# A change to a kernel

A Trainium2 kernel in raw Bass. Each change is traced through the code before it is run; then its result is given, and at the end why.

## The inputs

From the reference program:

~~~python
D_MODEL = 1024
BATCH = 1
SEQ = 256
DEPTH = 2
HEAD_DIM = 64
D_MIX = D_MODEL
SSM_WIDTH = D_MIX // 4
SSM_CH = 16
SSM_GROUPS = SSM_WIDTH // SSM_CH
SSM_STATE = 64
ATTN_HEADS = (D_MIX - SSM_WIDTH) // (2 * HEAD_DIM)
MLA_HEADS = ATTN_HEADS
MLA_NOPE = HEAD_DIM
MLA_ROPE = HEAD_DIM // 2
MLA_V = HEAD_DIM
MLA_Q_RANK = 192
MLA_KV_RANK = 128
NSA_HEADS = ATTN_HEADS
NSA_KV_HEADS = 2
NSA_REP = NSA_HEADS // NSA_KV_HEADS
NSA_DIM = HEAD_DIM
CMP_BLOCK = 32
CMP_STRIDE = 16
SEL_BLOCK = 64
SEL_TOPN = 8
WINDOW = 256
REL_BUCKETS = 32
REL_MAX_DIST = 128
XATTN_HEADS = 4
XATTN_DIM = D_MODEL // XATTN_HEADS
MEM_TOKENS = 256
FF_DENSE = 2816
N_EXPERTS = 8
TOP_K = 2
FF_EXPERT = 3584
Q_BLOCK = 128
ROPE_THETA = 10000.0
EPS = 1e-6
NEG_INF = -1e30
FORCE = 1e9
N_DENSE = (DEPTH + 1) // 2
N_MOE = DEPTH // 2
MLA_WIDTH = MLA_HEADS * MLA_V
NSA_WIDTH = NSA_HEADS * NSA_DIM
IN_COLS = sum(IN_SPLITS)
kernel_name = "hymba_s5_mla_nsa_moe_trunk"
~~~

The reference program's inputs, by name, type and shape:

~~~text
x: float32 [1, 256, 1024]
mem: float32 [1, 256, 1024]
w_in: float32 [2, 1024, 1778]
w_out: float32 [2, 1024, 1024]
mix_norm: float32 [2, 1024]
out_norm: float32 [2, 1024]
ssm_a_re: float32 [2, 16, 64]
ssm_a_im: float32 [2, 16, 64]
ssm_b_re: float32 [2, 16, 64, 16]
ssm_b_im: float32 [2, 16, 64, 16]
ssm_c_re: float32 [2, 16, 16, 64]
ssm_c_im: float32 [2, 16, 16, 64]
ssm_d: float32 [2, 256]
ssm_log_dt: float32 [2, 16]
ssm_w_glu: float32 [2, 256, 256]
mla_q_norm: float32 [2, 192]
mla_w_uq: float32 [2, 192, 576]
mla_kv_norm: float32 [2, 128]
mla_w_ukv: float32 [2, 128, 768]
nsa_cmp_pe: float32 [2, 2, 32, 64]
nsa_cmp_w1: float32 [2, 2, 2048, 64]
nsa_cmp_w2: float32 [2, 2, 64, 64]
rel_bias: float32 [32, 6]
xattn_norm: float32 [2, 1024]
mem_norm: float32 [2, 1024]
xattn_wq: float32 [2, 1024, 1024]
xattn_wkv: float32 [2, 1024, 2048]
xattn_wo: float32 [2, 1024, 1024]
ffn_norm: float32 [2, 1024]
dense_w_gate: float32 [1, 1024, 2816]
dense_w_up: float32 [1, 1024, 2816]
dense_w_down: float32 [1, 2816, 1024]
moe_router: float32 [1, 1024, 8]
moe_w_gate: float32 [1, 8, 1024, 3584]
moe_w_up: float32 [1, 8, 1024, 3584]
moe_w_down: float32 [1, 8, 3584, 1024]
final_norm: float32 [1024]
~~~

## The kernel

This version passes the check below. Parts that the changes do not touch are left out, as marked.

~~~python
import math
from contextlib import ExitStack
import concourse.bass as bass
from concourse import mybir
import numpy as np
ALU = mybir.AluOpType
ACT = mybir.ActivationFunctionType
AX = mybir.AxisListType
F32 = mybir.dt.float32
F32R = mybir.dt.float32r
U32 = mybir.dt.uint32
I32 = mybir.dt.int32
P = 128
D = 1024
KD = D // P
T = 256
TT = T // P
L = 2
NH = 6
# ... lines 20 to 27 left out
NE = 8
# ... lines 29 to 31 left out
NEG = -1e30
BUCKETS, MAX_DIST = 32, 128
RING = 6
SLOT = 2048
COMMON = 27
DENSE_CHUNKS = 3 * DENSE_PIECES
MOE_CHUNKS = 3 * MOE_PIECES
LAYER_CHUNKS = COMMON + DENSE_CHUNKS
assert LAYER_CHUNKS % RING == 0 and MOE_CHUNKS % RING == 0
CHUNKS = LAYER_CHUNKS + COMMON + NE * MOE_CHUNKS
MOE_FIRST = LAYER_CHUNKS + COMMON
LP = {}
# ... lines 44 to 46 left out
    LP[_n] = (_at, _w)
    _at += _w
LPW = _at
C_MIX, C_OUT, C_XN, C_MEM, C_FFN = 0, 8, 16, 24, 32
C_ARE, C_AIM, C_LDT, C_D, C_KVN, C_QN, C_PE = 40, 48, 56, 64, 66, 67, 69
# ... lines 52 to 77 left out
MEM_FIRST, MEM_VALUES = 7, 11
# ... lines 79 to 126 left out
MOE_COUNTS = {"onehot": 2, "gathered": NE, "xe": NE, "oh_t": 1, "oh": 1, "silu": NE * MOE_PIECES, "hid": NE * MOE_PIECES,
# ... lines 128 to 134 stand in the diff
    def __getitem__(self, name):
        return self.sems[name]
    def at(self, name, n):
        return self.turn * MOE_COUNTS[name] + n
def trunk(nc, x, mem, weights, lparams, consts, onehot, relb, fgain, out, scratch, routed, expert_out, mem_cols):
    with ExitStack() as ctx:
# ... lines 141 to 144 left out
        def over(name, shape, of, at=0):
            return nc.alloc_sbuf_tensor_at(name, shape, F32R, offset=place[of] + 4 * at)
        def sem(name):
            return ctx.enter_context(nc.semaphore(name))
        ring = sb("ring", [P, RING, SLOT])
        attn = sb("attn", [P, 3 * SLOT])
        h = sb("h", [P, TT, D])
        row = sb("row", [P, TT, D])
        col = sb("col", [P, KD, T])
        memraw = sb("memraw", [P, KD, T])
        btab = sb("btab", [P, NH, T])
        cst = sb("cst", [P, CSW])
        lp = sb("lp", [P, LPW])
# ... lines 158 to 163 left out
        vm = sb("vm", [P, TT, 384])
# ... lines 165 to 169 left out
        kc = attn[:, 3 * NH * T:4 * NH * T].rearrange("p (a b n) -> p a b n", a=2, b=3)
        pt = sb("pt", [P, 2, 512])
        xk = sb("xk", [P, KD, T])
        xv = sb("xv", [P, TT, D])
        small = sb("small", [P, 512])
        cp = sb("cp", [P, 2, 8, 32])
# ... lines 176 to 184 left out
        eight = sb("eight", [P, 16])
# ... lines 186 to 188 left out
        coll = over("coll", [P, KD, T], "xk")
# ... lines 190 to 196 left out
        idx = sb("idx", [P, 8], U32)
        to_slot = sb("to_slot", [P, 4], U32)
        from_slot = sb("from_slot", [P, 4], U32)
        flag = sb("flag", [1, 1], I32)
# ... lines 201 to 206 left out
        ident = cs("ident")
# ... lines 208 to 210 left out
        half = cs("half")
        cols = lpv("cols")
# ... lines 213 to 218 left out
        ct = lpv("ct").rearrange("p (c j n) -> p c j n", c=2, j=8)
# ... lines 220 to 225 left out
        bigf = big[:, :, :, :].rearrange("p a b n -> p (a b n)")
        state = [g[:, 0], g[:, 1]] + [lpv("uq")[:, i * 512:(i + 1) * 512].rearrange("p (c n) -> p c n", c=2) for i in range(2)]
        coluf = colu[:, :, :].rearrange("p k n -> p (k n)")
# ... lines 229 to 234 stand in the diff
        tmpd = w1f[:, 0:1024].rearrange("p (a n) -> p a n", a=4)
# ... lines 236 to 239 left out
        xkf = xk[:, :, :].rearrange("p k n -> p (k n)")
        xvf = xv[:, :, :].rearrange("p k n -> p (k n)")
        xq = big[:, 0, :, :]
        xo = big[:, 1, :, :]
        ss = small[:, 0:8]
        rstd = small[:, 8:16]
# ... lines 246 to 249 left out
        par = small[:, 248:376].rearrange("p (k n) -> p k n", k=16)
# ... lines 251 to 253 left out
        xsum = small[:, 412:420]
# ... lines 255 to 260 stand in the diff
        yb = banks[7]
        landed = [sem(f"landed{i}") for i in range(RING)]
        weights_used = sem("weights_used")
        mem_landed = sem("mem_landed")
        x_landed = sem("x_landed")
        cst_landed = sem("cst_landed")
        bias_landed = sem("bias_landed")
        cols_landed = sem("cols_landed")
        lp_landed = sem("lp_landed")
        next_lp_landed = sem("next_lp_landed")
        s_scr = sem("s_scr")
        s_out = sem("s_out")
        mem_kept = sem("mem_kept")
# ... lines 274 to 284 left out
        rstd_ready = lsem("rstd_ready")
# ... lines 286 to 297 left out
        ftab_ready = lsem("ftab_ready")
        ct_ready = lsem("ct_ready")
# ... lines 300 to 319 left out
        route = sem("route")
        route_pe = sem("route_pe")
        flag_ready = sem("flag_ready")
        moe_sems = {n: sem(f"moe_{n}") for n in MOE_COUNTS}
        moe = [ExpertPass(moe_sems, i) for i in range(2)]
        flag_again = sem("flag_again")
        final_ready = sem("final_ready")
        p_dve, p_act, p_pool, p_pe = sem("p_dve"), sem("p_act"), sem("p_pool"), sem("p_pe")
# ... lines 328 to 334 stand in the diff
            return banks[index(name) % ROT]
# ... lines 336 to 364 left out
        def layer_chunk_upper(act, l, c):
            act.wait_ge(landed[c % RING], 16 * (LAYER_CHUNKS // RING * l + c // RING + 1))
            if c >= 2:
                before = c - 1 if c == MEM_FIRST else c - 2
                act.wait_ge(weights_used, l * LAYER_CHUNKS + RING + before + 1)
            elif l:
                act.wait_ge(weights_used, RING + LAYER_CHUNKS - 2 + c)
            act.activation(upper_slot(c), ring[:, c % RING, :], ACT.Copy).then_inc(wt_upper[l], 1)
        def layer_chunk_lower(dve, l, c):
            dve.wait_ge(wt_upper[l], c + 1)
            dve.tensor_tensor(lower[:, c % RING, :], ring[:, c % RING, :], f32(upper_slot(c)), ALU.subtract).then_inc(wt_split[l], 1)
# ... lines 376 to 389 left out
        def dense_pe(pe, last_rows, last_columns):
# ... lines 391 to 446 left out
            pe.wait_ge(weights_used, RING + LAYER_CHUNKS)
        lg = bigf[:, 3072:3088].rearrange("p (t e) -> p t e", t=TT)
        sel = bigf[:, 3088:3104].rearrange("p (t e) -> p t e", t=TT)
# ... lines 450 to 455 stand in the diff
        router = cs("router")
        iota8 = cs("iota8")
        before = cs("before")
        ones = cs("ones")
        def route_on_pe(pe, last_rows, last_columns):
            for k in range(KD):
# ... lines 462 to 465 left out
                for t in range(TT):
                    ins = pe.matmul(banks[(7, 5)[t]][:, 0:8], col[:, k, t * P:(t + 1) * P], router[:, k * 8:(k + 1) * 8],
# ... lines 468 to 479 stand in the diff
        slot8 = bigf[:, 3200:3216].rearrange("p (t e) -> p t e", t=TT)
        over8 = bigf[:, 3216:3232].rearrange("p (t e) -> p t e", t=TT)
        base8 = bigf[:, 3232:3240]
        choice = bigf[:, 3264:3296].rearrange("p (t c e) -> p t c e", t=TT, c=2)
# ... lines 484 to 491 left out
        def moe_pe(pe, m, used, first):
# ... lines 493 to 518 left out
            def gather_first():
                pe.wait_ge(row_ready[1], 6)
                pe.wait_ge(m["onehot"], m.at("onehot", 1))
                for k in range(KD):
# ... lines 523 to 528 stand in the diff
                pe.wait_ge(m["xe"], m.at("xe", e))
                for k in range(KD):
                    ins = pe.transpose(banks[5 + k // 4][:, (k % 4) * P:(k % 4 + 1) * P], xr[:, buf, k * P:(k + 1) * P], ident)
                ins.then_inc(m["gathered"], 1)
# ... lines 533 to 553 left out
            def expert(e, buf, loads=None):
# ... lines 555 to 564 left out
                if loads is not None:
                    pe.wait_ge(m["xe"], m.at("xe", e + 2))
                    step(1, e, N - 1, buf, 1 - buf, stop=True)
                else:
# ... lines 569 to 576 stand in the diff
                    w = slice(k * 512, (k + 1) * 512)
                    kk = 4 * half + k
# ... lines 579 to 634 left out
        def moe_act(act, m, used, base, land, first, features):
# ... lines 636 to 643 left out
            def copy_units(i, g):
                act.wait_ge(m["htr"], m.at("htr", g + 1))
                act.activation(htu[:, i % 2, 0:256], banks[2][:, 0:256], ACT.Copy).then_inc(m["ht_up"], 1)
            def copy_onehot():
# ... lines 648 to 655 stand in the diff
                act.wait_ge(used, base + chunks)
# ... lines 657 to 702 left out
        def dense_dve(dve, last_half):
# ... lines 704 to 737 left out
            dve.wait_ge(weights_used, RING + LAYER_CHUNKS)
            for t in range(TT):
# ... lines 740 to 787 stand in the diff
                    ins = dve.tensor_scalar(oh[:, t, :], places, rank[:, t, 0:1], sel[:, t, 0:1], ALU.is_equal, ALU.mult)
                ins.then_inc(m["onehot"], 1)
            def gathered(e, buf):
                for k in range(KD):
                    if k % 4 == 0:
# ... lines 793 to 798 stand in the diff
# ... lines 799 to 819 left out
                dve.scalar_tensor_tensor(h[:, t, :], fetched[:, 2 * t + c, :], w, h[:, t, :], ALU.mult, ALU.add).then_inc(m["merged"], 1)
# ... lines 821 to 840 left out
            def add_last():
                dve.wait_ge(m["merged"], m.at("merged", 4))
                for t in range(TT):
                    for nn in range(2):
# ... lines 845 to 847 left out
# ... lines 848 to 858 stand in the diff
            with dve.Fori(0, NE // 2 - 1) as pair:
# ... lines 860 to 865 left out
        def moe_pool(pool, m, tile):
            places = cs("iota")[:, tile * P:(tile + 1) * P]
            n = [0]
            def link(ins):
                n[0] += 1
                ins.then_inc(m["index"], 1)
                pool.wait_ge(m["index"], m.at("index", n[0]))
            def load(e):
                pool.dma_start(xr[:, e % 2, :], routed[e * P:(e + 1) * P, :]).then_inc(m[f"rows{e % 2}"], 16)
# ... lines 875 to 910 left out
            for e in range(NE - 1):
# ... lines 912 to 917 left out
                pool.sem_inc(m["ye_free"], 1)
            for j in range(4):
                pool.indirect_dma_start(fetched[:, j, :], None, expert_out[:, :],
                                        bass.IndirectOffsetOnAxis(ap=from_slot[:, j:j + 1], axis=0)).then_inc(m["fetched"], 16)
# ... lines 922 to 934 stand in the diff
            def load_round(r, first, chunk):
                for s in range(RING):
                    sp.wait_ge(weights_used, r * RING + (first + s + 1))
# ... lines 938 to 951 stand in the diff
            sp.wait_ge(flag_again, 1)
# ... lines 953 to 962 left out
        def _(pe):
# ... lines 964 to 1011 left out
            def tokens_out(stage, c0, x_up, x_lo, parts=range(2)):
                for part in parts:
                    up, lo = split_chunk(c0 + part)
                    for t in range(TT):
# ... lines 1016 to 1023 left out
                            finish(name, ins)
# ... lines 1025 to 1047 stand in the diff
                features_out("u", 0, colr, coll, "h")
# ... lines 1049 to 1055 stand in the diff
                def state_inputs(j):
# ... lines 1057 to 1310 left out
        def _(act):
            A = act.activation
            seq = [0]
            def link(ins):
                seq[0] += 1
                ins.then_inc(act_seq, 1)
                act.wait_ge(act_seq, seq[0])
            def drained(ins):
                ins.then_inc(act_drained[l], 1)
            def scale_rows(n):
                act.wait_ge(rstd_ready[l], n)
                A(row[:, 0, :], h[:, 0, :], ACT.Copy, scale=rstd[:, 0:1]).then_inc(row_ready[l], 1)
            def transposes_upper(l, stage, gain, tiles=range(4), to=colr):
                for i in tiles:
                    wait_tile(act, l, f"{stage}T{i}")
                    for k in range(2):
                        kk = 2 * i + k
# ... lines 1328 to 1355 stand in the diff
                wait_tile(act, l, "zA")
                layer_chunk_upper(act, l, 3)
                drained(A(z[:, :, 0:256], bank("zA")[:, :].rearrange("p (t n) -> p t n", t=2), ACT.Copy))
                wait_tile(act, l, "zB")
                layer_chunk_upper(act, l, 4)
                b = bank("zB")[:, :].rearrange("p (t n) -> p t n", t=2)
# ... lines 1362 to 1370 stand in the diff
                    ins = A(kc[64:128, 0, gi, 0:255], b[:, 1:256], ACT.Copy)
                drained(ins)
                act.wait_ge(rstd_ready[l], 2)
# ... lines 1374 to 1376 left out
                A(z[:, 1, 192:320], z[:, 1, 192:320], ACT.Copy, scale=rstd[:, 5:6]).then_inc(z_ready[l], 1)
                wait_tile(act, l, "vs")
                if l:
                    act.wait_ge(mem_back, 16)
                for k in range(KD):
                    A(colr[:, k, :], memraw[:, k, :], ACT.Copy, scale=cols[:, C_MEM + k:C_MEM + k + 1]).then_inc(mem_upper[l], 1)
                wait_tile(act, l, "cqT")
                A(ql[:, 0, :], bank("cqT")[:, 0:256], ACT.Copy, scale=cols[:, C_QN:C_QN + 1])
                drained(A(ql[0:64, 1, :], bank("cqT")[0:64, 256:512], ACT.Copy, scale=cols[0:64, C_QN + 1:C_QN + 2]))
# ... lines 1386 to 1490 left out
                def rows_and_weights():
# ... lines 1492 to 1498 stand in the diff
                    layer_chunk_upper(act, 1, 0)
# ... lines 1500 to 1512 left out
        def _(dve):
            seq = [0]
            def link(ins):
                seq[0] += 1
                ins.then_inc(dve_seq, 1)
                dve.wait_ge(dve_seq, seq[0])
# ... lines 1519 to 1522 left out
            def tt(out, a, b, op):
                return dve.tensor_tensor(out, a, b, op)
            def squares(src, junk, to):
                return dve.tensor_tensor_reduce(junk, src, src, 1.0, 0.0, ALU.mult, ALU.add, to)
            def mean_eps(a, n, width):
                return dve.tensor_scalar(ss[:, a:a + n], ss[:, a:a + n], 1.0 / width, EPS, ALU.mult, ALU.add)
            def transposes_lower(stage, to, gain, n, tiles=range(4), up=colr):
                for i in tiles:
                    dve.wait_ge(tr_upper[l], n + i + 1)
                    for k in range(2):
                        kk = 2 * i + k
                        ins = dve.scalar_tensor_tensor(to[:, kk, :], bank(f"{stage}T{i}")[:, k * T:(k + 1) * T],
                                                       cols[:, gain + kk:gain + kk + 1], f32(up[:, kk, :]),
                                                       ALU.mult, ALU.subtract)
                    drained(ins)
            def norm_h(junk, l):
                for t in range(TT):
                    if l:
                        dve.wait_ge(ffn_added, 2 * t + 2)
                    ins = squares(h[:, t, :], junk[:, t * D:(t + 1) * D], ss[:, t:t + 1])
                link(ins)
                mean_eps(0, 2, D).then_inc(ss_ready[l], 1)
            def scale_rows(n):
                dve.wait_ge(rstd_ready[l], n)
                dve.tensor_scalar(row[:, 1, :], h[:, 1, :], rstd[:, 1:2], None, ALU.mult).then_inc(row_ready[l], 1)
# ... lines 1548 to 1580 stand in the diff
                magic = 12582912.0
# ... lines 1582 to 1589 left out
                link(dve.tensor_scalar(red, red, 3.1415925, -3.1415925, ALU.min, ALU.max))
# ... lines 1591 to 1596 stand in the diff
                link(tt(den, den, tmp, ALU.add))
# ... lines 1598 to 1607 left out
                link(tt(tmp, nr, li, ALU.mult))
# ... lines 1609 to 1626 stand in the diff
                    squares(z[:, t, 0:192], pt[:, 0, t * 192:(t + 1) * 192], ss[:, 2 + t:3 + t])
# ... lines 1628 to 1634 left out
                def rotate(out, x1, x2, c, s, shape):
# ... lines 1636 to 1642 left out
                    return tt(out[1], a, b, ALU.add)
# ... lines 1644 to 1649 stand in the diff
                b = bank("q0")[:, :].rearrange("p (m n) -> p m n", m=2)
# ... lines 1651 to 1658 left out
                for gi in range(2):
                    b = bank("cv")[gi * 64:(gi + 1) * 64, 0:T]
# ... lines 1661 to 1666 stand in the diff
                    wait_tile(dve, l, f"bu{j}")
                    if j == 0:
                        dve.wait_ge(ftab_ready[l], 1)
# ... lines 1670 to 1891 left out
                def last_half(low):
# ... lines 1893 to 1897 left out
# ... lines 1898 to 1914 stand in the diff
                squares(h[:, t, :], bigf[:, t * D:(t + 1) * D], ss[:, t:t + 1]).then_inc(f_dve, 1)
            dve.wait_ge(f_dve, 2)
            mean_eps(0, 2, D).then_inc(f_dve, 1)
# ... lines 1918 to 1922 left out
        def _(pool):
            seq = [0]
            def link(ins):
                seq[0] += 1
                ins.then_inc(pool_seq, 1)
                pool.wait_ge(pool_seq, seq[0])
            def tt(out, a, b, op):
                return pool.tensor_tensor(out, a, b, op)
# ... lines 1931 to 1944 stand in the diff
                link(pool.tensor_copy(im[:, :, 0:1], par[:, 7, :].unsqueeze(2)))
                def double(m):
                    a, b = (f[:, :, m - 1:m].broadcast_to([P, 8, m]) for f in (re, im))
                    x = gf[:, 0:8 * m].rearrange("p (j n) -> p j n", j=8)
                    y = kTf[:, 512:512 + 8 * m].rearrange("p (j n) -> p j n", j=8)
                    tt(re[:, :, m:2 * m], re[:, :, 0:m], a, ALU.mult)
                    tt(x, im[:, :, 0:m], b, ALU.mult)
                    tt(im[:, :, m:2 * m], re[:, :, 0:m], b, ALU.mult)
                    link(tt(y, im[:, :, 0:m], a, ALU.mult))
                    tt(re[:, :, m:2 * m], re[:, :, m:2 * m], x, ALU.subtract)
# ... lines 1955 to 1964 stand in the diff
# ... lines 1965 to 2004 left out
        at, w = CS[name]
# ... lines 2006 to 2059 left out
        for now, after in zip(flat, flat[1:]):
# ... lines 2061 to 2101 left out
        at, w = LP[name]
# ... lines 2103 to 2107 left out
    for at, name in ((C_MIX, "mix_norm"), (C_OUT, "out_norm"), (C_XN, "xattn_norm"), (C_MEM, "mem_norm"), (C_FFN, "ffn_norm"),
                     (C_ARE, "ssm_a_re"), (C_AIM, "ssm_a_im"), (C_D, "ssm_d"), (C_KVN, "mla_kv_norm")):
# ... lines 2110 to 2128 left out
    ct = np.zeros((P, 2, 8, 32), np.float32)
# ... lines 2130 to 2133 left out
        for i, (bn, cn) in enumerate((("ssm_b_re", "ssm_c_re"), ("ssm_b_im", "ssm_c_im"))):
# ... lines 2135 to 2143 left out
    cst, onehot = constants()
    at, w = CS["router"]
    cst[:, at:at + w] = blocks(a["moe_router"][0]).reshape(P, w)
    relb = np.concatenate([a["rel_bias"], np.full((1, NH), NEG / 8, np.float32)], axis=0)
# ... lines 2148 to 2155 left out
    scratch = nc.dram_tensor("skewed_bias", (NH, P, 384), F32, kind="Internal").ap()
    routed = nc.dram_tensor("routed_rows", ((NE + 4) * P, D), F32, kind="Internal").ap()
    mem_cols = nc.dram_tensor("memory_columns", (P, KD * T), F32, kind="Internal").ap()
# ... lines 2159 to 2162 left out
~~~

## The check

Each version is built for the chip and then run in the instruction-level simulator with its race detector on. The run must end, and the outputs must be finite and agree with the reference within bounds. A version can fail by a data race, a semaphore race, a deadlock, NaN or inf, wrong values, a read of memory that it has not written, or a refusal by the build. The simulator fills memory that was never written with NaN and refuses most reads of bytes that still belong to an earlier tile. The race detector takes semaphore waits and drains, with what follows from them, as order. Queue order serves between TensorE's matmuls and transposes, except in the row-tile case below; on another engine it does not order a compute instruction's write after an earlier compute instruction's read, whatever the distance. It also counts as data races, when nothing orders them, two engines on one PSUM bank and 32-partition quadrant, reads included; two matmuls from different row tiles of one tiling mode into one bank and quadrant; and two Pool instructions in which different Q7 cores both read or both write the same 16 partitions, the cores being counted from each operand's start partition. A wait on an engine's compute instruction covers its earlier compute instructions. Most reads of SBUF or PSUM bytes last written under another tensor's name are refused, padding included.

## Change 1, to the kernel above

~~~diff
--- before.py
+++ after.py
@@ -128,7 +128,7 @@
               "htr": NE * MOE_PIECES, "ht": NE * MOE_PIECES, "ht_up": NE * MOE_PIECES, "y": NE + 1, "scat": 4, "added": 4,
               "upper": NE * MOE_CHUNKS, "split": NE * MOE_CHUNKS, "xe_up": NE * KD, "index": INDEX_STEPS, "sent": 64,
               "rows0": 16 * (NE // 2 - 1), "rows1": 16 * (NE // 2), "stored": 16 * (NE - 1), "ye_free": NE, "fetched": 64,
-              "merged": 4}
+              "merged": 4, "half": 1, "xe_half": 1}
 class ExpertPass:
     def __init__(self, sems, turn):
         self.sems, self.turn = sems, turn
@@ -229,6 +229,10 @@
         kTf = attn[:, NH * T:2 * NH * T]
         gf = g[:, :, :, :].rearrange("p a b n -> p (a b n)")
         memrawf = memraw[:, :, :].rearrange("p k n -> p (k n)")
+        memrows = memrawf.rearrange("p (t n) -> p t n", t=TT)
+        bias = attn[:, 2 * NH * T:2 * NH * T + NH * 384].rearrange("p (h n) -> p h n", h=NH)
+        biasrows = vm[0:33, :, :].rearrange("p t n -> p (t n)")
+        btabf = btab[:, :, :].rearrange("p h n -> p (h n)")
         memrf = memr[:, :, :].rearrange("p k n -> p (k n)")
         colrf = colr[:, :, :].rearrange("p k n -> p (k n)")
         w1f = lpv("w1")
@@ -255,6 +259,9 @@
         xnm = small[:, 420:428]
         xri = small[:, 428:436]
         ssh = small[:, 436:440]
+        top = small[:, 448:464].rearrange("p (t e) -> p t e", t=2)
+        tied = small[:, 464:480]
+        keep = small[:, 480:496]
         xsc = small[:, 440:442]
         banks = [ctx.enter_context(nc.psum_tensor(f"bank{i}", [P, 512], F32)) for i in range(8)]
         ob = [banks[5], banks[6]]
@@ -328,7 +335,6 @@
         f_dve, f_act, f_pool = sem("f_dve"), sem("f_act"), sem("f_pool")
         fg_landed = sem("fg_landed")
         zeroed = sem("zeroed")
-        row_free = sem("row_free")
         def index(name):
             return NAMES.index(name)
         def bank(name):
@@ -450,6 +456,7 @@
         comb = bigf[:, 3104:3120].rearrange("p (t e) -> p t e", t=TT)
         rank = bigf[:, 3120:3136].rearrange("p (t e) -> p t e", t=TT)
         oh1 = bigf[:, 3136:3152].rearrange("p (t e) -> p t e", t=TT)
+        sel16 = bigf[:, 3088:3104]
         cnt = bigf[:, 3152:3160]
         idf = bigf[:, 3160:3168]
         wd = bigf[:, 3168:3176]
@@ -468,12 +475,10 @@
                                     start=(k == 0), stop=(k == KD - 1))
             ins.then_inc(route_pe, 1)
             pe.wait_ge(route, 1)
-            pe.matmul(banks[6][:, 0:8], before, sel[:, 0, :], start=True, stop=True)
-            pe.matmul(banks[6][:, 8:16], before, sel[:, 1, :], start=True, stop=False)
-            pe.matmul(banks[6][:, 8:16], ones, sel[:, 0, :], start=False, stop=True)
-            pe.matmul(banks[6][:, 16:24], ones, sel[:, 0, :], start=True, stop=False)
-            pe.matmul(banks[6][:, 16:24], ones, sel[:, 1, :], start=False, stop=True).then_inc(route_pe, 1)
-            pe.wait_ge(route, 2)
+            pe.matmul(banks[6][:, 0:16], before, sel16, start=True, stop=False, skip_group_check=True)
+            pe.matmul(banks[6][:, 8:16], ones, sel[:, 0, :], start=False, stop=True, skip_group_check=True).then_inc(route_pe, 1)
+            pe.matmul(banks[7][:, 16:24], ones, sel[:, 0, :], start=True, stop=False)
+            pe.matmul(banks[7][:, 16:24], ones, sel[:, 1, :], start=False, stop=True).then_inc(route_pe, 1)
         xr = memraw[:, :, :].rearrange("p (b k) n -> p b (k n)", b=2)
         fetched = lp[:, 128:128 + 4 * D].rearrange("p (j n) -> p j n", j=4)
         fg = lp[:, 128 + 4 * D:128 + 5 * D]
@@ -523,6 +528,8 @@
                     for t in range(TT):
                         ins = pe.matmul(banks[5 + k // 4][:, (k % 4) * P:(k % 4 + 1) * P], row[:, t, k * P:(k + 1) * P], oh[:, t, :],
                                         start=(t == 0), stop=(t == TT - 1))
+                    if k == KD // 2 - 1:
+                        ins.then_inc(m["half"], 1)
                 ins.then_inc(m["gathered"], 1)
             def turn_rows(e, buf, loads):
                 pe.wait_ge(m[f"rows{buf}"], m.at(f"rows{buf}", 16 * loads))
@@ -569,8 +576,11 @@
                     turn(1, N * e + N - 1)
                     down(1, N * e + N - 1, stop=True, final=True)
             gather_first()
-            pe.wait_ge(m["xe"], m.at("xe", 1))
             for half in range(2):
+                if half == 0:
+                    pe.wait_ge(m["xe_half"], m.at("xe_half", 1))
+                else:
+                    pe.wait_ge(m["xe"], m.at("xe", 1))
                 pe.wait_ge(m["split"], m.at("split", half + 1))
                 up, lo = upper[:, third(first + half), :], lower[:, (first + half) % RING, :]
                 for k in range(4):
@@ -648,8 +658,12 @@
                 act.wait_ge(m["oh_t"], m.at("oh_t", 1))
                 act.activation(ohT, banks[7][:, 0:256], ACT.Copy).then_inc(m["oh"], 1)
             def gathered(e, buf):
-                act.wait_ge(m["gathered"], m.at("gathered", e + 1))
+                first_rows = isinstance(e, int) and e == 0
+                if first_rows:
+                    act.wait_ge(m["half"], m.at("half", 1))
                 for k in range(KD):
+                    if k == (KD // 2 if first_rows else 0):
+                        act.wait_ge(m["gathered"], m.at("gathered", e + 1))
                     act.activation(xeu[buf][:, k, :], banks[5 + k // 4][:, (k % 4) * P:(k % 4 + 1) * P], ACT.Copy,
                                    scale=cols[:, C_FFN + k:C_FFN + k + 1]).then_inc(m["xe_up"], 1)
             def expert_rows(e, chunks):
@@ -740,48 +754,51 @@
                 for n in range(2):
                     hs = h[:, t, n * 512:(n + 1) * 512]
                     dve.tensor_tensor(hs, hs, banks[2 * t + n][:, :], ALU.add).then_inc(ffn_added, 1)
-        def route_on_dve(dve):
+        def router_on_dve(dve):
             n = [0]
             def link(ins):
                 n[0] += 1
                 ins.then_inc(ar1, 1)
                 dve.wait_ge(ar1, n[0])
-            dve.wait_ge(route_pe, 1)
-            for t in range(TT):
-                link(dve.tensor_copy(lg[:, t, :], banks[(7, 5)[t]][:, 0:8]))
-            for t in range(TT):
-                for choice in (oh1, sel):
-                    link(dve.max(eight[:, 0:8], lg[:, t, :]))
-                    link(dve.max_index(idx[:, :], eight[:, 0:8], lg[:, t, :]))
-                    if choice is oh1:
-                        dve.tensor_copy(wd[:, 4 + t:5 + t], eight[:, 0:1])
-                    else:
-                        dve.tensor_tensor(wd[:, t:t + 1], eight[:, 0:1], wd[:, 4 + t:5 + t], ALU.subtract)
-                    link(dve.tensor_copy(idf, idx[:, :]))
-                    link(dve.tensor_scalar(choice[:, t, :], iota8, idf[:, 0:1], None, ALU.is_equal))
-                    if choice is oh1:
-                        link(dve.scalar_tensor_tensor(lg[:, t, :], oh1[:, t, :], NEG, lg[:, t, :], ALU.mult, ALU.add))
-            link(dve.tensor_copy(comb, sel))
-            link(dve.tensor_tensor(sel, sel, oh1, ALU.add))
-            dve.tensor_copy(eight[:, 8:9], eight[:, 0:1]).then_inc(route, 1)
-            dve.wait_ge(route_pe, 2)
-            dve.tensor_copy(rank, banks[6][:, 0:16].rearrange("p (t e) -> p t e", t=TT))
-            link(dve.tensor_copy(cnt, banks[6][:, 16:24]))
-            dve.tensor_copy(eight[:, 9:10], cnt[:, 0:1]).then_inc(route, 1)
-            link(dve.tensor_reduce(eight[:, 10:11], cnt, AX.X, ALU.max))
-            dve.tensor_scalar(flag[0:1, 0:1], eight[0:1, 10:11], float(P) + 0.5, None, ALU.is_gt).then_inc(flag_ready, 1)
-            dve.wait_ge(rstd_ready[1], 5)
-            link(dve.tensor_tensor(wd[:, 0:2], wd[:, 0:2], rstd[:, 0:2], ALU.mult))
-            dve.wait_ge(flag_ready, 1)
-            dve.tensor_copy(eight[:, 11:12], eight[:, 10:11]).then_inc(route, 1)
-            dve.wait_ge(route, 4)
-            link(dve.tensor_scalar(wd[:, 2:4], wd[:, 0:2], 1.0, None, ALU.add))
-            link(dve.reciprocal(wd[:, 2:4], wd[:, 2:4]))
-            link(dve.tensor_tensor(wd[:, 0:2], wd[:, 0:2], wd[:, 2:4], ALU.mult))
-            for t in range(TT):
-                link(dve.tensor_scalar(comb[:, t, :], comb[:, t, :], wd[:, t:t + 1], None, ALU.mult))
-                link(dve.scalar_tensor_tensor(comb[:, t, :], oh1[:, t, :], wd[:, 2 + t:3 + t], comb[:, t, :], ALU.mult, ALU.add))
-        def moe_dve(dve, m, tile, first, routing):
+            def first_equal(to, value):
+                link(dve.tensor_tensor(tied.rearrange("p (t e) -> p t e", t=TT), lg, value.broadcast_to([P, TT, 8]), ALU.is_equal))
+                link(dve.tensor_tensor_scan(rank.rearrange("p t e -> p (t e)"), keep, tied, 0.0, ALU.mult, ALU.add))
+                link(dve.scalar_tensor_tensor(to, rank, 1.0, tied.rearrange("p (t e) -> p t e", t=TT), ALU.is_equal, ALU.mult))
+            def choose():
+                link(dve.tensor_scalar(keep.rearrange("p (t e) -> p t e", t=TT), iota8.unsqueeze(1).broadcast_to([P, TT, 8]),
+                                       1.0, None, ALU.min))
+                dve.wait_ge(route_pe, 1)
+                for t in range(TT):
+                    ins = dve.tensor_copy(lg[:, t, :], banks[(7, 5)[t]][:, 0:8])
+                link(ins)
+                for t in range(TT):
+                    ins = dve.max(top[:, t, :], lg[:, t, :])
+                link(ins)
+                first_equal(oh1, top[:, :, 0:1])
+                link(dve.scalar_tensor_tensor(lg, oh1, NEG, lg, ALU.mult, ALU.add))
+                first_equal(comb, top[:, :, 1:2])
+                dve.tensor_tensor(sel, comb, oh1, ALU.add).then_inc(route, 1)
+                dve.wait_ge(route_pe, 2)
+                link(dve.tensor_copy(rank, banks[6][:, 0:16].rearrange("p (t e) -> p t e", t=TT)))
+            def differences():
+                dve.wait_ge(rstd_ready[1], 5)
+                link(dve.tensor_tensor(wd[:, 0:2], top[:, :, 1], top[:, :, 0], ALU.subtract))
+                dve.tensor_tensor(wd[:, 0:2], wd[:, 0:2], rstd[:, 0:2], ALU.mult).then_inc(route, 1)
+                dve.wait_ge(route_pe, 3)
+                link(dve.tensor_copy(cnt, banks[7][:, 16:24]))
+                link(dve.tensor_reduce(eight[:, 10:11], cnt, AX.X, ALU.max))
+                dve.tensor_scalar(flag[0:1, 0:1], eight[0:1, 10:11], float(P) + 0.5, None, ALU.is_gt).then_inc(flag_ready, 1)
+            def shares():
+                dve.wait_ge(flag_ready, 1)
+                dve.wait_ge(route, 3)
+                link(dve.tensor_scalar(wd[:, 2:4], wd[:, 0:2], 1.0, None, ALU.add))
+                link(dve.reciprocal(wd[:, 2:4], wd[:, 2:4]))
+                link(dve.tensor_tensor(wd[:, 0:2], wd[:, 0:2], wd[:, 2:4], ALU.mult))
+                for t in range(TT):
+                    link(dve.tensor_scalar(comb[:, t, :], comb[:, t, :], wd[:, t:t + 1], None, ALU.mult))
+                    link(dve.scalar_tensor_tensor(comb[:, t, :], oh1[:, t, :], wd[:, 2 + t:3 + t], comb[:, t, :], ALU.mult, ALU.add))
+            return choose, differences, shares
+        def moe_dve(dve, m, tile, first, choose, differences, shares):
             places = cs("iota")[:, tile * P:(tile + 1) * P]
             def onehot_first():
                 for t in range(TT):
@@ -793,6 +810,8 @@
                         dve.wait_ge(m["xe_up"], m.at("xe_up", KD * e + k + 4))
                     ins = dve.scalar_tensor_tensor(xel[buf][:, k, :], banks[5 + k // 4][:, (k % 4) * P:(k % 4 + 1) * P],
                                                    cols[:, C_FFN + k:C_FFN + k + 1], f32(xeu[buf][:, k, :]), ALU.mult, ALU.subtract)
+                    if k == KD // 2 - 1 and isinstance(e, int) and e == 0:
+                        ins.then_inc(m["xe_half"], 1)
                 ins.then_inc(m["xe"], 1)
             def low(c, e, n=0):
                 lower_part(dve, first, c, m["upper"], m.at("upper", MOE_CHUNKS * e + c + 1 + n), m["split"])
@@ -848,11 +867,13 @@
                         dve.scalar_tensor_tensor(hs, banks[(5, 6, 7, 2)[q]][:, :], comb[:, t, NE - 1:NE], hs,
                                                  ALU.mult, ALU.add).then_inc(m["added"], 1)
             low(0, 0)
-            routing()
+            choose()
             onehot_first()
+            differences()
             low(1, 0)
+            shares()
+            gathered(0, 0)
             low(2, 0)
-            gathered(0, 0)
             product(0, 0)
             low(3, 0)
             low(4, 0)
@@ -922,13 +943,9 @@
         block = ctx.enter_context(nc.Block())
         @block.sync
         def _(sp):
-            sp.dma_start(row[:, :, :], mem.rearrange("(t p) n -> p t n", p=P)).then_inc(mem_landed, 16)
+            sp.dma_start(h[:, :, :], x.rearrange("(t p) n -> p t n", p=P)).then_inc(x_landed, 16)
             sp.dma_start(cst[:, :], consts).then_inc(cst_landed, 16)
-            sp.dma_start(bigf[0:33, 0:512], onehot).then_inc(bias_landed, 16)
-            sp.dma_start(bigf[0:33, 512:518], relb).then_inc(bias_landed, 16)
-            sp.dma_start(h[:, :, :], x.rearrange("(t p) n -> p t n", p=P)).then_inc(x_landed, 16)
             ncols = LP["cols"][1]
-            sp.dma_start(lp[:, 0:ncols], lparams[0][:, 0:ncols]).then_inc(cols_landed, 16)
             def load(q, chunk):
                 sp.wait_ge(weights_used, q + 1)
                 sp.dma_start(ring[:, q % RING, :], weights[chunk]).then_inc(landed[q % RING], 16)
@@ -938,14 +955,13 @@
                     sp.dma_start(ring[:, (first + s) % RING, :], weights[chunk + r * RING + s]).then_inc(landed[(first + s) % RING], 16)
             for s in range(RING):
                 load(s, s)
+                if s == 1:
+                    sp.dma_start(memrows, mem.rearrange("(t p) n -> p t n", p=P)).then_inc(mem_landed, 16)
+            load(RING, RING)
             sp.dma_start(lp[:, ncols:], lparams[0][:, ncols:]).then_inc(lp_landed, 16)
-            sp.wait_ge(p_dve, 4 + NH)
-            sp.dma_start(scratch[:, :, :].rearrange("h p n -> p h n"),
-                         bigf[:, 1408:1408 + NH * 384].rearrange("p (h n) -> p h n", h=NH)).then_inc(s_scr, 16)
-            sp.wait_ge(s_scr, 16)
-            skew = bass.AP(scratch.tensor, 127, [[383, P], [P * 384, NH], [1, T]])
-            sp.dma_start(btab[:, :, :], skew).then_inc(s_scr, 16)
-            with sp.Fori(1, CHUNKS // RING) as r:
+            for q in range(RING + 1, 2 * RING):
+                load(q, q)
+            with sp.Fori(2, CHUNKS // RING) as r:
                 load_round(r, 0, 0)
             for q in range(CHUNKS // RING * RING, CHUNKS):
                 load(q, q)
@@ -1025,23 +1041,24 @@
                         elif t == TT - 1:
                             ins.then_inc(weights_used, 1)
             pe.sem_inc(weights_used, RING)
+            pe.wait_ge(p_dve, 2)
+            for hh in range(NH):
+                mm(banks[2 + hh][:, 0:384], biasrows[:, hh * P:(hh + 1) * P], pt[0:33, 0, 0:384],
+                   start=True, stop=True).then_inc(p_pe, 1)
             pe.wait_ge(cst_landed, 16)
             pe.wait_ge(p_act, 2)
-            for i in range(4):
+            pe.wait_ge(p_dve, 3)
+            def turn_memory(i):
+                if i == 0:
+                    pe.wait_ge(p_dve, 6)
+                    pe.wait_ge(p_act, 4)
+                if i == 3:
+                    pe.wait_ge(p_act, 5)
                 for k in range(2):
                     for t in range(TT):
                         f = (2 * i + k) * P
-                        ins = pe.transpose(banks[i][:, (k * TT + t) * P:(k * TT + t + 1) * P], row[:, t, f:f + P], ident)
+                        ins = pe.transpose(banks[5 + i % 3][:, (k * TT + t) * P:(k * TT + t + 1) * P], memrows[:, t, f:f + P], ident)
                 ins.then_inc(p_pe, 1)
-            pe.wait_ge(p_dve, 4)
-            for hh in range(NH):
-                b = banks[4 + hh % 4]
-                if hh >= 4:
-                    pe.wait_ge(p_dve, 4 + hh - 3)
-                mm(b[:, 0:384], bigf[0:33, 640 + hh * P:640 + (hh + 1) * P], bigf[0:33, 0:384],
-                   start=True, stop=True).then_inc(p_pe, 1)
-            pe.wait_ge(p_act, 6)
-            pe.wait_ge(p_dve, 4 + NH)
             for l in range(L):
                 pe.wait_ge(row_ready[l], 2)
                 transpose_rows("h")
@@ -1049,7 +1066,12 @@
                 narrow_tokens_out("zA", 1, colr, coll)
                 narrow_tokens_out("zB", 2, colr, coll)
                 features_out("q0", 3, colr, coll)
+                if l == 0:
+                    for i in range(3):
+                        turn_memory(i)
                 features_out("q1", 4, colr, coll)
+                if l == 0:
+                    turn_memory(3)
                 for v, name in enumerate(("ck", "cv")):
                     half_features_out(name, 5, v, colr, coll)
                 narrow_tokens_out("vs", 6, colr, coll)
@@ -1328,28 +1350,44 @@
                         ins = A(to[:, kk, :], bank(f"{stage}T{i}")[:, k * T:(k + 1) * T], ACT.Copy,
                                 scale=cols[:, gain + kk:gain + kk + 1])
                     ins.then_inc(tr_upper[l], 1)
-            act.wait_ge(p_pool, 1)
-            for t in range(TT):
-                A(row[:, t, :], row[:, t, :], ACT.Copy, scale=rstd[:, 6 + t:7 + t]).then_inc(p_act, 1)
-            for i in range(4):
-                act.wait_ge(p_pe, i + 1)
-                if i == 3:
-                    act.sem_inc(row_free, 1)
-                A(memraw[:, 2 * i:2 * i + 2, :], banks[i][:, :], ACT.Copy).then_inc(p_act, 1)
-            for l in range(L):
-                if l:
-                    act.wait_ge(next_lp_landed, 16)
-                else:
-                    layer_chunk_upper(act, 0, 0)
-                    layer_chunk_upper(act, 0, 1)
-                scale_rows(1)
-                act.wait_ge(cols_landed, 16)
+            def bias_drain(hh):
+                act.wait_ge(p_pe, hh + 1)
+                A(bias[:, hh, :], banks[2 + hh][:, 0:384], ACT.Copy).then_inc(p_act, 1)
+            def step_lengths(l):
                 A(par[:, 0, :], cols[:, C_LDT:C_LDT + 8], ACT.Exp).then_inc(trig_ready[l], 1)
-                transposes_upper(l, "h", C_MIX)
+            def trigonometry(l):
                 act.wait_ge(par_ready[l], 1)
                 A(par[:, 6, :], par[:, 1, :], ACT.Exp).then_inc(trig_ready[l], 1)
                 A(par[:, 7, :], par[:, 4, :], ACT.Sin).then_inc(trig_ready[l], 1)
                 A(par[:, 8, :], par[:, 5, :], ACT.Sin).then_inc(trig_ready[l], 1)
+            def memory_scale():
+                act.wait_ge(p_pool, 1)
+                for t in range(TT):
+                    A(memrows[:, t, :], memrows[:, t, :], ACT.Copy, scale=rstd[:, 6 + t:7 + t]).then_inc(p_act, 1)
+            def memory_drain(i):
+                act.wait_ge(p_pe, NH + (2 if i == 0 else 4))
+                A(memraw[:, 2 * i:2 * i + 2, :], banks[5 + i % 3][:, :], ACT.Copy).then_inc(p_act, 1)
+            act.dma_start(pt[0:33, 0, :], onehot).then_inc(bias_landed, 16)
+            act.dma_start(pt[0:33, 1, 0:NH], relb).then_inc(bias_landed, 16)
+            act.dma_start(lp[:, 0:LP["cols"][1]], lparams[0][:, 0:LP["cols"][1]]).then_inc(cols_landed, 16)
+            act.wait_ge(cols_landed, 16)
+            step_lengths(0)
+            bias_drain(0)
+            trigonometry(0)
+            bias_drain(1)
+            for l in range(L):
+                if l:
+                    act.wait_ge(next_lp_landed, 16)
+                scale_rows(1)
+                if l:
+                    step_lengths(l)
+                else:
+                    layer_chunk_upper(act, 0, 0)
+                transposes_upper(l, "h", C_MIX)
+                if l:
+                    trigonometry(l)
+                else:
+                    layer_chunk_upper(act, 0, 1)
                 wait_tile(act, l, "u")
                 layer_chunk_upper(act, l, 2)
                 drained(A(uT[:, :, :], bank("u")[:, :], ACT.Copy))
@@ -1362,9 +1400,18 @@
                 A(z[:, :, 256:352], b[:, :, 0:96], ACT.Copy)
                 A(gates, b[:, :, 96:114], ACT.Tanh, scale=0.5)
                 drained(A(kwr[:, :, :], b[:, :, 114:242], ACT.Copy))
+                if l == 0:
+                    memory_scale()
                 layer_chunk_upper(act, l, 5)
+                if l == 0:
+                    memory_drain(0)
                 layer_chunk_upper(act, l, 6)
+                if l == 0:
+                    for i in range(1, 4):
+                        memory_drain(i)
                 wait_tile(act, l, "ck")
+                if l == 0:
+                    act.wait_ge(s_scr, 16)
                 for gi in range(2):
                     b = bank("ck")[gi * 64:(gi + 1) * 64, 0:T]
                     A(kc[0:64, 0, gi, :], b, ACT.Copy)
@@ -1492,7 +1539,7 @@
                     act.wait_ge(rstd_ready[l], 5)
                     for t in range(TT):
                         A(row[:, t, :], h[:, t, :], ACT.Copy, scale=rstd[:, t:t + 1]).then_inc(row_ready[l], 1)
-                    act.wait_ge(route, 3)
+                    act.wait_ge(route, 2)
                     A(wd[:, 0:2], wd[:, 0:2], ACT.Exp).then_inc(route, 1)
                 if l == 0:
                     dense_act(act, first_features, last_features)
@@ -1548,33 +1595,13 @@
             for ap, v in ((ql[64:128, 1, :], 0.0), (hid[:, :, :], 0.0), (pc[:, :, :, :], 0.0),
                           (xc[:, :, :, :], NEG)):
                 dve.memset(ap, v)
-            dve.wait_ge(mem_landed, 16)
-            for t in range(TT):
-                ins = squares(row[:, t, :], xvf[:, t * D:(t + 1) * D], ss[:, 6 + t:7 + t])
-            ins.then_inc(p_dve, 1)
-            dve.wait_ge(p_dve, 1)
-            mean_eps(6, 2, D).then_inc(p_dve, 1)
-            dve.wait_ge(bias_landed, 32)
-            dve.tensor_scalar(bigf[0:33, 512:518], bigf[0:33, 512:518], 8.0, None, ALU.mult).then_inc(p_dve, 1)
-            dve.wait_ge(p_dve, 3)
-            dve.tensor_copy(bigf[0:33, 640:1408].rearrange("p (h n) -> p h n", h=NH),
-                            bigf[0:33, 512:518].unsqueeze(2).broadcast_to([33, NH, P])).then_inc(p_dve, 1)
-            for hh in range(NH):
-                dve.wait_ge(p_pe, 4 + hh + 1)
-                dve.tensor_copy(bigf[:, 1408 + hh * 384:1408 + (hh + 1) * 384], banks[4 + hh % 4][:, 0:384]).then_inc(p_dve, 1)
-            dve.wait_ge(x_landed, 16)
-            for l in range(L):
-                norm_h(xkf, l)
-                dve.wait_ge(row_free, 1)
-                scale_rows(1)
-                if l == 0:
-                    layer_chunk_lower(dve, l, 0)
-                transposes_lower("h", coll, C_MIX, 0)
-                if l == 0:
-                    layer_chunk_lower(dve, l, 1)
-                q = [par[:, i, :] for i in range(16)]
-                dt_, x1, th, kk, red, ab, mag, sn, cn, abr, abi, den, nr, fr, fi, tmp = q
-                lr, li = cols[:, C_ARE:C_ARE + 8], cols[:, C_AIM:C_AIM + 8]
+            def bias_drain(hh):
+                dve.wait_ge(p_pe, hh + 1)
+                dve.tensor_copy(bias[:, hh, :], banks[2 + hh][:, 0:384]).then_inc(p_dve, 1)
+            q = [par[:, i, :] for i in range(16)]
+            dt_, x1, th, kk, red, ab, mag, sn, cn, abr, abi, den, nr, fr, fi, tmp = q
+            lr, li = cols[:, C_ARE:C_ARE + 8], cols[:, C_AIM:C_AIM + 8]
+            def angles(l):
                 dve.wait_ge(trig_ready[l], 1)
                 tt(x1, lr, dt_, ALU.mult)
                 link(tt(th, li, dt_, ALU.mult))
@@ -1591,6 +1618,32 @@
                 link(dve.tensor_scalar(ab, red, -1.0, None, ALU.mult))
                 link(tt(ab, ab, red, ALU.min))
                 dve.tensor_scalar(ab, ab, 1.0, math.pi / 2, ALU.mult, ALU.add).then_inc(par_ready[l], 1)
+            dve.wait_ge(bias_landed, 32)
+            dve.tensor_scalar(pt[0:33, 1, 0:NH], pt[0:33, 1, 0:NH], 8.0, None, ALU.mult).then_inc(p_dve, 1)
+            dve.wait_ge(p_dve, 1)
+            dve.tensor_copy(biasrows.rearrange("p (h n) -> p h n", h=NH),
+                            pt[0:33, 1, 0:NH].unsqueeze(2).broadcast_to([33, NH, P])).then_inc(p_dve, 1)
+            angles(0)
+            dve.wait_ge(x_landed, 16)
+            for l in range(L):
+                norm_h(xkf, l)
+                if l == 0:
+                    for hh in (2, 3):
+                        bias_drain(hh)
+                scale_rows(1)
+                if l == 0:
+                    for hh in (4, 5):
+                        bias_drain(hh)
+                    layer_chunk_lower(dve, l, 0)
+                transposes_lower("h", coll, C_MIX, 0)
+                if l == 0:
+                    layer_chunk_lower(dve, l, 1)
+                    dve.wait_ge(mem_landed, 16)
+                    for t in range(TT):
+                        link(squares(memrows[:, t, :], btabf[:, 0:D], ss[:, 6 + t:7 + t]))
+                    mean_eps(6, 2, D).then_inc(p_dve, 1)
+                else:
+                    angles(l)
                 layer_chunk_lower(dve, l, 2)
                 tt(den, lr, lr, ALU.mult)
                 link(tt(tmp, li, li, ALU.mult))
@@ -1609,18 +1662,6 @@
                 link(tt(fi, fi, tmp, ALU.subtract))
                 link(tt(fi, fi, den, ALU.mult))
                 layer_chunk_lower(dve, l, 3)
-                dve.wait_ge(lp_landed, 16)
-                frb, fib = (f.unsqueeze(2).broadcast_to([P, 8, 32]) for f in (fr, fi))
-                t0 = pt[:, 0, 0:256].rearrange("p (j n) -> p j n", j=8)
-                t1 = pt[:, 1, 0:256].rearrange("p (j n) -> p j n", j=8)
-                tt(cp[:, 0], ct[:, 0], frb, ALU.mult)
-                tt(t0, ct[:, 1], fib, ALU.mult)
-                tt(cp[:, 1], ct[:, 0], fib, ALU.mult)
-                link(tt(t1, ct[:, 1], frb, ALU.mult))
-                tt(cp[:, 0], cp[:, 0], t0, ALU.subtract)
-                dve.scalar_tensor_tensor(cp[:, 1], cp[:, 1], -1.0, t1, ALU.mult, ALU.subtract).then_inc(ct_ready[l], 1)
-                link(dve.memset(kc[:, :, 2, :], 0.0))
-                dve.tensor_copy(kc[:, :, 2, 0:32:2], cols[:, C_PE:C_PE + 32].rearrange("p (v m) -> p v m", v=2))
                 layer_chunk_lower(dve, l, 4)
                 wait_drained(dve, l, "zB")
                 for t in range(TT):
@@ -1644,6 +1685,10 @@
                 rotate((krp[:, :, 64:80], krp[:, :, 80:96]), z[:, :, 320:336], z[:, :, 336:352], cos2, sin2,
                        [P, 2, 16]).then_inc(rope_ready[l], 1)
                 layer_chunk_lower(dve, l, 5)
+                if l == 0:
+                    dve.wait_ge(s_scr, 16)
+                link(dve.memset(kc[:, :, 2, :], 0.0))
+                dve.tensor_copy(kc[:, :, 2, 0:32:2], cols[:, C_PE:C_PE + 32].rearrange("p (v m) -> p v m", v=2))
                 dve.memset(qz[64:128, 0:3, :], 0.0)
                 dve.memset(qz[0:64, 3:6, :], 0.0)
                 wait_tile(dve, l, "q0")
@@ -1661,6 +1706,16 @@
                     dve.tensor_copy(kc[0:64, 1, gi, :], b)
                     ins = dve.tensor_copy(kc[64:128, 1, gi, 0:255], b[:, 1:256])
                 drained(ins)
+                dve.wait_ge(lp_landed, 16)
+                frb, fib = (f.unsqueeze(2).broadcast_to([P, 8, 32]) for f in (fr, fi))
+                t0 = pt[:, 0, 0:256].rearrange("p (j n) -> p j n", j=8)
+                t1 = pt[:, 1, 0:256].rearrange("p (j n) -> p j n", j=8)
+                tt(cp[:, 0], ct[:, 0], frb, ALU.mult)
+                tt(t0, ct[:, 1], fib, ALU.mult)
+                tt(cp[:, 1], ct[:, 0], fib, ALU.mult)
+                link(tt(t1, ct[:, 1], frb, ALU.mult))
+                tt(cp[:, 0], cp[:, 0], t0, ALU.subtract)
+                dve.scalar_tensor_tensor(cp[:, 1], cp[:, 1], -1.0, t1, ALU.mult, ALU.subtract).then_inc(ct_ready[l], 1)
                 wait_tile(dve, l, "vs")
                 drained(dve.tensor_copy(vs[:, :, :], bank("vs")[:, :].rearrange("p (t n) -> p t n", t=2)))
                 def states(j):
@@ -1898,17 +1953,18 @@
                     feature_columns((2, 3))
                     link(half_squares("xw", 1, 1))
                     row_mean()
-                def routing():
+                choose, differences, shares = router_on_dve(dve)
+                def last_half_and_choose():
                     last_half(lambda c: None)
-                    route_on_dve(dve)
+                    choose()
                 if l == 0:
                     dense_dve(dve, last_half)
                 else:
-                    moe_dve(dve, moe[0], 0, MOE_FIRST, routing)
+                    moe_dve(dve, moe[0], 0, MOE_FIRST, last_half_and_choose, differences, shares)
             dve.sem_inc(flag_again, 1)
             v = dve.value_load(flag[0:1, 0:1], min_val=0, max_val=1)
             with dve.If(v == 1):
-                moe_dve(dve, moe[1], 1, CHUNKS, lambda: None)
+                moe_dve(dve, moe[1], 1, CHUNKS, *[lambda: None] * 3)
             with dve.Else():
                 dve.nop()
             for t in range(TT):
@@ -1931,14 +1987,13 @@
             def power(a, n, counter):
                 tt(rstd[:, a:a + n], ss[:, a:a + n], half[:, 0:1].broadcast_to([P, n]), ALU.pow).then_inc(counter, 1)
             pool.wait_ge(cst_landed, 16)
-            pool.wait_ge(p_dve, 2)
-            power(6, 2, p_pool)
-            pool.wait_ge(p_act, 6)
-            pool.dma_start(mem_cols, memrawf).then_inc(mem_kept, 16)
             for l in range(L):
                 pool.wait_ge(ss_ready[l], 1)
                 power(0, 2, rstd_ready[l])
-                pool.wait_ge(s_scr, 16)
+                if l == 0:
+                    pool.wait_ge(p_act, 2)
+                    pool.wait_ge(p_dve, 6)
+                    pool.dma_start(scratch[:, :, :].rearrange("h p n -> p h n"), bias).then_inc(s_scr, 16)
                 pool.wait_ge(trig_ready[l], 4)
                 re, im = ftab[:, 0], ftab[:, 1]
                 pool.tensor_copy(re[:, :, 0:1], par[:, 8, :].unsqueeze(2))
@@ -1955,10 +2010,22 @@
                     return tt(im[:, :, m:2 * m], im[:, :, m:2 * m], y, ALU.add)
                 for m in (1, 2, 4, 8, 16, 32):
                     link(double(m))
+                if l == 0:
+                    pool.wait_ge(p_dve, 7)
+                    power(6, 2, p_pool)
+                    link(double(64))
+                    double(128).then_inc(ftab_ready[l], 1)
                 pool.wait_ge(ss_ready[l], 2)
                 power(2, 4, rstd_ready[l])
-                link(double(64))
-                double(128).then_inc(ftab_ready[l], 1)
+                if l == 0:
+                    pool.wait_ge(p_act, 8)
+                    pool.dma_start(mem_cols, memrawf).then_inc(mem_kept, 16)
+                    pool.wait_ge(s_scr, 16)
+                    skew = bass.AP(scratch.tensor, 127, [[383, P], [P * 384, NH], [1, T]])
+                    pool.dma_start(btab[:, :, :], skew).then_inc(s_scr, 16)
+                else:
+                    link(double(64))
+                    double(128).then_inc(ftab_ready[l], 1)
                 for j in range(8):
                     pool.wait_ge(scan_ready[l], j + 1)
                     gg = state[j % 4]
~~~

### Trace

1. Hunks in order.
 - `MOE_COUNTS` gains `half` and `xe_half`. New views: `memrows` (memraw), `bias` (attn 3072:5376), `biasrows` (vm), `btabf`, and `top`/`tied`/`keep` (small 448:496). `row_free` goes; `sel16` is added.
 - Router PE: bank 6 columns 0:16, counts moved to bank 7 columns 16:24, `route_pe` to 3, one `route` wait gone.
 - Expert 0: `half` after k=3 on PE, split waits on ACT and PE, `xe_half` on DVE.
 - Router DVE: split into `choose`, `differences`, `shares`; first maximum found by a scan; `gathered(0, 0)` moved before `low(2, 0)`.
 - SP: x first, mem into memraw, lp later, ring round 1 unrolled.
 - PE: bias matmuls in banks 2..7; memory transposes in banks 5,6,7 after q0 and q1.
 - ACT/DVE/Pool: bias DMAs on ACT, bias drains, early trigonometry, memory scaling inside layer 0, scratch and skew DMAs on Pool, kc and cp blocks moved.

2. Does the two-matmul prefix sum work? The first matmul starts bank 6 and writes 0:16, setting bits there. The second, with `start=False`, adds `ones`×sel[0] to 8:16. Columns 0:8 are complete. Same group, one bank, PE order, so the sums match the old ones.

3. Bank 7 now holds counts. DVE copies lg from banks 7 and 5 and links before sel is written; PE waits `route` 1. The next printed bank writers are `gather_first` in banks 5,6, after `onehot`, which follows the linked rank copy from bank 6. Later PE work waits `xe_half`, which DVE raises after the cnt read in `differences`. ohT in bank 7 is consumed by `copy_onehot`; its writer is left out, and the printed `gather_first` writes no bank 7.

4. `route`: choose → 1, differences → 2, ACT waits 2 and Exp → 3, shares waits 3. `route_pe`: 1, 2, 3, with DVE waits 1, 2, 3. No wait can be met by another increment. ACT must reach `route` 2 before `low(1, 0)`, or raise upper 2 first; either order proceeds, since neither of DVE's two earlier increments needs upper 2.

5. Scan values: iota8 starts at 0, because it was compared with `idf`. So `keep` is 0,1,…,1 twice, resetting at each token tile. With tied 0,1,0,1 the rank is 0,1,1,2, and `is_equal 1` times tied gives 0,1,0,0. That is the first maximum. Knocking it out with NEG and comparing with `top[:, :, 1:2]` gives the second, also under a tie. Every dependent step is linked. The small range 448:496 lies above the printed views.

6. Expert 0 halves. PE raises `half` after k=3, bank 5 complete; ACT reads bank 5 while PE fills bank 6. DVE reads bank 5 after `xe_up` 4, bank 6 after 8. PE's half 0 reads k 0..3 after `xe_half`; half 1 reads k 4..7 after `xe`. Per pass each new semaphore rises once, as `at` assumes. `gathered(0, 0)` is DVE's call with integer e equal to 0.

7. Prologue bias. ACT loads pt[0:33]; DVE waits 32, scales (p_dve 1), broadcasts to vm (2). PE waits 2 and writes banks 2..7 (p_pe 1..6). ACT drains banks 2,3 (p_act 1,2). DVE drains banks 4,5,6,7 (p_dve 3..6). Before layer tiles PE waits p_act 2 and p_dve 3, freeing banks 2,3,4; banks 0,1 are untouched. Banks 5..7 wait for p_dve 6 in `turn_memory(0)`.

8. Cycle among ACT, DVE and Pool? ACT step_lengths → trig 1. DVE has already raised p_dve 2, so PE serves `bias_drain(0)`. `angles(0)` gives par_ready 1, trigonometry gives trig 4. DVE norm_h → ss_ready → Pool rstd 1 before Pool waits p_act 2 and p_dve 6. DVE then drains. No cycle.

9. Memory. DVE squares rows into btab, linked, p_dve 7. Pool p_pool 1; ACT scales in place, p_act 3,4. PE turn 0 waits p_act 4. In-place question: drain i writes flat 512i..512i+511 of memraw, while turn i reads 256i..256i+255 and the same plus 1024. Drain 0 overwrites inputs of turns 0 and 1: it waits p_pe 8, both done. Drains 1,2,3 wait p_pe 10, all turns done. Turn 3 reuses bank 5 after p_act 5, which is drain 0. Each closes.

10. Deadlock around it: `layer_chunk_upper(5)` needs chunk 3 used, q0, before turn 0. `layer_chunk_upper(6)` needs chunk 4, q1, before turn 3. Pool waits p_act 8 only after rstd 2. SP loads chunk 6 at weights_used 7, then lp; the chunks up to cv need no lp block. All advance.

11. `bias` overlaps kc (4608:5376). ACT and DVE both wait s_scr 16 before kc; Pool itself waits 16 before the skew DMA, so the count is unambiguous. Pool's doubling scratch ends at attn column 3072, exactly below bias. btab is loaded after p_dve 7, so its junk use is over.

12. DVE now waits lp_landed after cv. The ct operands follow it. pt scratch: the z squares precede, and `link(dve.memset(kc...))` separates them. The left-out rotate lines may name tables; nothing printed places them in lp.

13. ACT reads memraw k=2..7 for colr after its own drains 1..3. The old PE wait on p_act 6 covered this. Now only Pool waits for p_act 8. wait_tile "vs" depends on chunk 6, whose upper part precedes those drains. So no printed semaphore covers this read after write. At least four kc copies and a z scaling stand between on the same ACT queue. The check's stated same-engine exception names a write after a read. The Trainium skill's VectorE page measured staleness only between adjacent instructions, and says one intervening op removes it; it gives that for DVE. This remains a residual risk rather than a demonstrated stale value. Drain 0 is covered by turn 3.

14. SP rounds: q=6..11 unrolled equals r=1, and `Fori(2, …)` waits 12+s+1, continuing exactly. The memory copy to DRAM follows p_act 8, so it holds all four drains.

15. Weighing: counts, banks and the in-place permutation close. The riskiest new access is the in-place memory drain over rows still being transposed, closed by `act.wait_ge(p_pe, NH + (2 if i == 0 else 4))`. The open point is the ACT read-back of step 13, possible as a data race. A pass is forecast, with a race as the main alternative.

Verdict before the run: it passes the check (chance of passing: 64 in 100).

### Result

The version failed with a data race.

~~~text
RaceCondition: Single-core race (core 0)
READ(memraw) without proper synchronization with prior op WRITE(memraw) which is Activation instruction #34, but this READ is only synchronized with Activation instructions through #33.
Prior Instruction I-6794 : ACT Activation wait:S[p_pe]>=10 out=[dt.float32@memraw_set+512:[[2048, 128], [1, 512]]] in=[dt.float32@bank6_set:[[512, 128], [1, 512]], 0, 1, 0] func=ActivationFunctionType.Copy  update:S[p_act]++1
Current Instruction I-6813 : ACT Activation out=[dt.float32r@colr_59_set+512:[[2048, 128], [1, 256]]] in=[dt.float32@memraw_set+512:[[2048, 128], [1, 256]], 0, dt.float32@lp_set+26:[[7269, 128], [1, 1]], 0] func=ActivationFunctionType.Copy  update:S[mem_upper_0]++1
~~~

## Trying a fix

Step 13 found this fault. Instruction #34 is `memory_drain(1)`, with `p_pe` >= 10 and `bank6`; the `colr` copy at `memraw` +512 is covered only through #33, `memory_drain(0)`. A repair can make ACT wait for `p_act` 8, which also covers drains 2 and 3.

~~~diff
--- before.py
+++ after.py
@@ -1426,4 +1426,6 @@
                 if l:
                     act.wait_ge(mem_back, 16)
+                else:
+                    act.wait_ge(p_act, 8)
                 for k in range(KD):
                     A(colr[:, k, :], memraw[:, k, :], ACT.Copy, scale=cols[:, C_MEM + k:C_MEM + k + 1]).then_inc(mem_upper[l], 1)
~~~

`p_act` receives two bias drains, two memory scalings and four memory drains, so 8 means all of `memraw` is rewritten. All eight precede the new wait on ACT's own queue, so it adds no cycle. DVE reads that follow `mem_upper` inherit the order. The main remaining risk is a second race hidden by this one, in the moved `cp` scratch in `pt` or in the router, whose later users are partly left out. Chance of passing: 77 in 100.

The patched version passed the check.

The run confirms that the wait for `p_act` 8 removes the race; the patched version was not run on a chip. The patch cures the fault: it adds one wait, in layer 0 only, and takes back nothing of the change. One reading in the try is false: #33 is not `memory_drain(0)`. "layer_chunk_upper(act, l, 6)" issues an activation between drain 0 and drain 1, so #33 is that one.

## Why change 1 failed

The deciding rule is the check's: semaphore waits and drains, with what follows from them, give order, and queue order serves between TensorE's matmuls and transposes, except in the row-tile case, but not between ACT's compute instructions. Before the change, PE passed `pe.wait_ge(p_act, 6)` before the layer loop, so ACT's later tile waits covered the drains.

Harm on a chip is unsettled: the Trainium skill's VectorE page reports stale reads between consecutive instructions, removed by one intervening DVE op. Here several ACT operations intervene.

The trace in hindsight. Step 13 went wrong. It found the exact pair, wrote "So no printed semaphore covers this read after write", and then called it "a residual risk". It leaned on distance in the ACT queue and on the words "The check's stated same-engine exception names a write after a read". The check's sentence adds a case; it gives ACT no queue order for a read after a write.

The step also weighed a chip measurement which, as it noted itself, is given for DVE; such a measurement gives the checker no order. Pool's `pool.wait_ge(p_act, 8)` orders the DMA and not ACT's read, and `act.wait_ge(mem_back, 16)` stands only under `if l:`. Step 15 then ranked the wrong access as riskiest: the in-place drain that it named does close by its `p_pe` waits. The patched version gives layer 0 its own wait.

To carry over. When a change moves a buffer's producer or its reader and both run on the same non-TensorE engine, check which semaphore wait or drain now covers the last write that the read needs. Where a compute instruction's increment starts another chain, a wait met through that chain covers that engine's compute instructions only up to and including that one.
